# A change to a kernel

A Trainium2 kernel in Tile. Each change is traced through the code before it is run; then its result is given, and at the end why.

## The inputs

From the reference program:

~~~python
D_MODEL = 1024
BATCH = 1
SEQ = 128
DEPTH = 1
DEC_BATCH = 1
DEC_SEQ = 512
PAST_LEN = 128
GRID_W = 64
MLA_HEADS = 8
QK_NOPE = 128
QK_ROPE = 64
V_HEAD = 128
Q_LORA = 256
KV_LORA = 256
ROPE_BASE = 10000.0
ATTN_BLOCK = 128
SSD_HEADS = 16
SSD_HEADDIM = 64
SSD_INNER = SSD_HEADS * SSD_HEADDIM
SSD_GROUPS = 4
SSD_STATE = 64
SSD_CONV = 3
SSD_CHUNK = 128
SSD_CONV_DIM = SSD_INNER + 2 * SSD_GROUPS * SSD_STATE
D_FF = 2816
FFN_CONV = 3
EPS = 1e-6
IN_SPLITS = (Q_LORA, KV_LORA, QK_ROPE, SSD_INNER, SSD_INNER, SSD_GROUPS * SSD_STATE,
             SSD_GROUPS * SSD_STATE, 2 * SSD_HEADS, D_MODEL, D_MODEL)
IN_COLS = Q_LORA + KV_LORA + QK_ROPE + 2 * SSD_INNER + 2 * SSD_GROUPS * SSD_STATE + 2 * SSD_HEADS + 2 * D_MODEL
kernel_name = "hybrid_mla_ssd_convffn_diffusion_step"
~~~

The reference program's inputs, by name, type and shape:

~~~text
x_prompt: float32 [1, 128, 1024]
x_sample: float32 [1, 512, 1024]
c: float32 [1, 1024]
cache_ckv: float32 [1, 1, 128, 256]
cache_krope: float32 [1, 1, 128, 64]
state_ssd: float32 [1, 1, 2, 16, 64, 64]
c_ctx: float32 [1024]
w_ada: float32 [1, 1024, 6144]
b_ada: float32 [1, 6144]
norm_attn_g: float32 [1, 1024]
w_in: float32 [1, 1024, 5216]
q_norm_g: float32 [1, 256]
kv_norm_g: float32 [1, 256]
w_uq: float32 [1, 256, 1536]
w_ukv: float32 [1, 256, 2048]
w_o_mla: float32 [1, 1024, 1024]
ssd_conv_w: float32 [1, 3, 1536]
ssd_conv_b: float32 [1, 1536]
ssd_dt_bias: float32 [1, 2, 16]
ssd_A_log: float32 [1, 2, 16]
ssd_D: float32 [1, 16]
ssd_norm_g: float32 [1, 1024]
w_o_ssd: float32 [1, 1024, 1024]
w_out: float32 [1, 1024, 1024]
norm_ffn_g: float32 [1, 1024]
w_up: float32 [1, 1024, 5632]
ffn_conv_w: float32 [1, 3, 5632]
ffn_conv_b: float32 [1, 5632]
w_down: float32 [1, 2816, 1024]
final_norm_g: float32 [1024]
~~~

## The kernel

This version passes the check below.

~~~python
import math
from contextlib import ExitStack
import numpy as np
import concourse.bass as bass
import concourse.tile as tile
from concourse import mybir
from concourse._compat import with_exitstack
F32 = mybir.dt.float32
F32R = mybir.dt.float32r
AF = mybir.ActivationFunctionType
ALU = mybir.AluOpType
AX = mybir.AxisListType
D = 1024
NP = 128
NS = 512
T = NP + NS
CTX = 128
KD = D // 128
H = 8
HP = H // 2
SH = 16
NG = 4
NC = T // 128
DFF = 2816
NF = DFF // 128
HALF = 384
GRID_W = 64
EPS = 1e-6
RAW = 4
WARM = 40
WARM2 = 24
NR1 = 4
SCALE = 1.0 / math.sqrt(192)
L0 = 512 - HALF
V_GATT, V_GFFN, V_GFIN, V_BADA = 0, 8, 16, 24
V_GQ, V_GKV, V_GSSD, V_DSSD = 72, 74, 76, 84
V_CW, V_CB = 92, 128
V_FW, V_FB = 140, 272
V_DTB, V_ALOG, V_EPS, V_END = 316, 348, 380, 381
@with_exitstack
def trunk_kernel(ctx: ExitStack, tc: tile.TileContext, a: dict):
    nc = tc.nc
    PE, ACT, DVE, POOL = nc.tensor, nc.scalar, nc.vector, nc.gpsimd
    cp = ctx.enter_context(tc.tile_pool(name="cp", bufs=1))
    ws = ctx.enter_context(tc.tile_pool(name="ws", bufs=2))
    pg = ctx.enter_context(tc.tile_pool(name="pg", bufs=21))
    pp = ctx.enter_context(tc.tile_pool(name="pp", bufs=2, space=bass.MemoryType.PSUM))
    uid = [0]
    def nm(s):
        uid[0] += 1
        return f"{s}{uid[0]}"
    def page(dt=F32, pool=None):
        return (pool or pg).tile([128, T], dt, tag="pgr", name=nm("pg"))
    def stage():
        return pg.tile([128, T], F32, tag="stg", name=nm("st"), bufs=2)
    def big():
        return pp.tile([128, 1024], F32, tag="big", name=nm("big"), bufs=2)
    def small():
        return pp.tile([128, 512], F32, tag="sm", name=nm("sm"), bufs=4)
    def f(x):
        return x.bitcast(F32)
    def sub(eng, out, x, hi):
        eng.tensor_tensor(out, x, f(hi), ALU.subtract)
    def split(hi, lo, src, eng=None):
        ACT.copy(hi, src)
        sub(eng or DVE, lo, src, hi)
    wn = [0]
    def wpair(pool=None, bufs=2):
        p = pool or ws
        return (
            p.tile([128, 1024], F32R, tag="whi", name=nm("whi"), bufs=bufs),
            p.tile([128, 1024], F32R, tag="wlo", name=nm("wlo"), bufs=bufs),
        )
    def wload(src, n, eng=None, pair=None):
        raw = ws.tile([128, 1024], F32, tag="raw", name=nm("raw"), bufs=RAW)
        nc.sync.dma_start(raw[:, :n], src)
        hi, lo = pair or wpair()
        split(hi[:, :n], lo[:, :n], raw[:, :n], eng or POOL)
        return hi, lo
    def mm3(outs, hi, lo, rhs, first, last):
        plan = [(hi, rhs[0]), (hi, rhs[1]), (lo, rhs[0])]
        for i, (w, r) in enumerate(plan):
            for o, s in outs:
                PE.matmul(o, w, r[:, s], start=first and i == 0, stop=last and i == 2)
    def halves(ps):
        return [(ps[:, L0:512], slice(0, HALF)), (ps[:, 512 : 512 + T - HALF], slice(HALF, T))]
    def mid(ps):
        return ps[:, L0 : L0 + T]
    GROUPS = ((0, slice(0, NP)), (1, slice(NP, T)))
    cv = cp.tile([128, KD, 2], F32)
    nc.scalar.dma_start(cv, a["cvec"])
    vec = cp.tile([128, V_END], F32)
    nc.scalar.dma_start(vec, a["vecs"])
    cons = cp.tile([128, 6 * 128], F32)
    nc.scalar.dma_start(cons, a["consts"])
    ident, ones, le, ge, gt, lt = (cons[:, i * 128 : (i + 1) * 128] for i in range(6))
    gtr = cp.tile([128, 128], F32R)
    ACT.copy(gtr, gt)
    ltr = cp.tile([128, 128], F32R)
    ACT.copy(ltr, lt)
    eps = vec[:, V_EPS : V_EPS + 1]
    mod = cp.tile([128, 48, 2], F32)
    a1 = cp.tile([128, 8, 2], F32)
    a2 = cp.tile([128, 8, 2], F32)
    def sumsq(sqs, c):
        ps = small()
        for i in range((c.stop - c.start) // 128):
            o = c.start + i * 128
            for n, sq in enumerate(sqs):
                PE.matmul(ps[:, i : i + 1], sq[:, o : o + 128], ones[:, 0:1], start=n == 0, stop=n == len(sqs) - 1)
        return ps
    def rstd_cols(ps, n, nt):
        st = ws.tile([128, 8], F32, tag="rst", name=nm("rst"), bufs=2)[:, 0:nt]
        ACT.activation(st, ps[:, 0:nt], AF.Sqrt, bias=eps, scale=1.0 / n)
        DVE.reciprocal(st, st)
        return st
    def diag(dg, st):
        for i in range(st.shape[1]):
            DVE.tensor_scalar(dg[:, i * 128 : (i + 1) * 128], ident, st[:, i : i + 1], None, ALU.mult)
    def rstd_rows(ps, n, c):
        w = c.stop - c.start
        dg = ws.tile([128, HALF], F32, tag="dg", name=nm("dg"), bufs=1)[:, 0:w]
        diag(dg, rstd_cols(ps, n, w // 128))
        rp = small()[:, 0:w]
        PE.matmul(rp, ones, dg, start=True, stop=True)
        return rp
    dummy = cp.tile([128, 1], F32)
    def sqrt_table(x):
        ACT.activation(dummy, x[:, 0:1], AF.Sqrt)
    PARTS = (slice(0, HALF), slice(HALF, T))
    def rstd_full(sq, n, out, dg):
        st = rstd_cols(sumsq([sq], slice(0, T)), n, NC)
        diag(dg, st)
        for c in PARTS:
            rp = small()[:, 0 : c.stop - c.start]
            PE.matmul(rp, ones, dg[:, c], start=True, stop=True)
            ACT.copy(out[:, c], rp)
    def add_sq(acc, x, sq):
        ACT.activation(sq, x, AF.Square)
        if acc is not None:
            POOL.tensor_tensor(sq, sq, acc, ALU.add)
        return sq
    def ada_mm(js, raws=None):
        n = len(js)
        ps = small()
        for i, j in enumerate(js):
            raw = raws[i] if raws else ws.tile([128, 1024], F32, tag="raw", name=nm("raw"), bufs=RAW)
            nc.sync.dma_start(raw, a["w_ada"][j])
            for s in range(2):
                for g in range(4):
                    k = 2 * g + s
                    PE.matmul(
                        ps[32 * g : 32 * g + 32, i * 128 : (i + 1) * 128],
                        cs[:, k, :],
                        raw[:, k * 128 : (k + 1) * 128],
                        start=s == 0,
                        stop=s == 1,
                        tile_position=(0, 32 * g),
                    )
        sb = raw[:, 0 : n * 128]
        ACT.copy(sb, ps[:, 0 : n * 128])
        return ps, sb
    def ada_sum(js, ps, sb):
        n = len(js)
        pt = ps[:, 256 : 256 + n * 128]
        for i in range(n):
            c = slice(i * 128, (i + 1) * 128)
            PE.transpose(pt[:, c], sb[:, c], ident)
        st = ws.tile([128, 2, 2], F32, tag="adast", name=nm("adast"), bufs=2)
        DVE.tensor_reduce(st[:, 0:n, :], pt.rearrange("p (i g r) -> p i r g", g=4, r=32)[:, :, 0:2, :], AX.X, ALU.add)
        for i, j in enumerate(js):
            DVE.tensor_scalar(mod[:, j, :], st[:, i, :], vec[:, V_BADA + j : V_BADA + j + 1], None, ALU.add)
    def ada_rows(tiles, tile, nraw):
        crow = []
        for r in range(2):
            t = tile("crow", 2)
            nc.sync.dma_start(t, a["crow"][r : r + 1, :].to_broadcast([128, D]))
            ACT.activation(t, t, AF.Silu)
            crow.append(t)
        left = list(tiles)
        def step(after):
            j = left.pop(0)
            raw = tile("araw", nraw)
            nc.sync.dma_start(raw, a["w_adar"][j - 16])
            with tc.issue_after(after.ins):
                for r in range(2):
                    out = raw if r else tile("junk", 1)
                    DVE.scalar_tensor_tensor(out, raw, 1.0, crow[r], ALU.mult, ALU.mult, accum_out=mod[:, j, r : r + 1])
                DVE.tensor_scalar(mod[:, j, :], mod[:, j, :], vec[:, V_BADA + j : V_BADA + j + 1], None, ALU.add)
        return step
    def scale_col(out, sc, g):
        DVE.tensor_scalar(out, sc, 1.0, vec[:, g : g + 1], ALU.add, ALU.mult)
    def modulate(xn, acol, sh, hi, lo, eng):
        for r, s in GROUPS:
            DVE.tensor_scalar(xn[:, s], xn[:, s], acol[:, r : r + 1], sh[:, r : r + 1], ALU.mult, ALU.add)
        ACT.copy(hi, xn)
        sub(eng, lo, xn, hi)
    xn = []
    sqp = ctx.enter_context(ExitStack())
    tmp = sqp.enter_context(tc.tile_pool(name="tmp", bufs=3))
    warm = tmp.tile([128, 512], F32R, name="warm", bufs=1)
    DVE.memset(f(warm), 0.0)
    wps = small()
    def warm_up(n):
        for _ in range(n):
            PE.matmul(wps, warm[:, 0:128], warm, start=True, stop=True)
    warm_up(WARM)
    for k in range(KD):
        t = page()
        nc.sync.dma_start(t, a["xT"][k])
        xn.append(t)
    cs = cp.tile([128, KD, 32], F32)
    DVE.memset(cs, 0.0)
    ACT.activation(cs[:, :, 0:2], cv, AF.Silu)
    sqrt_table(vec[:, V_EPS : V_EPS + 1])
    parts = {}
    hT = []
    def ada_h(k):
        js = (8 + k, k)
        parts[k] = (js, *ada_mm(js, [tmp.tile([128, 1024], F32, tag="araw", name=nm("araw"), bufs=8) for _ in range(2)]))
    def ada_col(k):
        ada_sum(*parts.pop(k))
        scale_col(a1[:, k, :], mod[:, 8 + k, :], V_GATT + k)
    def make_h(k):
        (POOL if k in (3, 5) else DVE).tensor_tensor(xn[k], xn[k], r, ALU.mult)
        hi, lo = page(F32R), page(F32R)
        modulate(xn[k], a1[:, k, :], mod[:, k, :], hi, lo, POOL if k in (1, 3, 5) else DVE)
        hT.append((hi, lo))
    sqs = []
    for k in range(KD):
        sq = tmp.tile([128, T], F32, tag="sq", name=nm("sq"), bufs=5)
        ACT.activation(sq, xn[k], AF.Square)
        sqs.append(sq)
        if k == 3:
            POOL.tensor_tensor(sq, sq, sqs[2], ALU.add)
        elif k != 2 and k:
            DVE.tensor_tensor(sqs[0], sqs[0], sq, ALU.add)
        if k == 6:
            DVE.tensor_tensor(sqs[0], sqs[0], sqs[3], ALU.add)
    ada_h(0)
    ada_col(0)
    first = [(a["w_ckv"][0], 128), (a["w_ckv"][1], 128), (a["w_krdt"], 96)]
    first = [wload(src, KD * m, pair=wpair(tmp, 3), eng=POOL) + (m,) for i, (src, m) in enumerate(first)]
    r = tmp.tile([128, T], F32, tag="r", name="r0", bufs=2)
    rstd_full(sqs[0], D, r, tmp.tile([128, T], F32, tag="r", name="dg0", bufs=2))
    ada_h(1)
    ada_col(1)
    kv = [page(), page()]
    krdt = cp.tile([128, T], F32)
    outs3 = [halves(big()), halves(big()), [(small()[:, 0:HALF], slice(0, HALF)), (small()[:, 0 : T - HALF], slice(HALF, T))]]
    with tc.manual_schedule(engines={PE.engine, ACT.engine, DVE.engine}):
        make_h(0)
        make_h(1)
        warm_up(WARM2)
        for k in range(KD):
            if k < KD - 2:
                ada_h(k + 2)
            for (hi, lo, m), outs in zip(first, outs3):
                s = slice(k * m, (k + 1) * m)
                mm3([(o[:m], c) for o, c in outs], hi[:, s], lo[:, s], hT[k], k == 0, k == KD - 1)
            if k < KD - 2:
                ada_col(k + 2)
                make_h(k + 2)
    for dst, outs in zip(kv + [krdt[:96]], outs3):
        for o, c in outs:
            ACT.copy(dst[:, c], o[: dst.shape[0]])
    sqp.close()
    def proj(src, n=128, m=128):
        hi, lo = wload(src, KD * m)
        ps = big()
        for k in range(KD):
            s = slice(k * m, (k + 1) * m)
            outs = [(o[:m], c) for o, c in halves(ps)]
            mm3(outs, hi[:, s], lo[:, s], hT[k], k == 0, k == KD - 1)
        return ps
    scr = {}
    def spill(name, m, st):
        d = tc.dram_tile([128, T], F32, name=f"scr_{name}{m}")
        nc.sync.dma_start(d, st)
        scr[name, m] = d
    def gate_tile(name, m):
        ps = proj(a["w_" + name][m])
        st = stage()
        ACT.copy(st, mid(ps))
        spill(name, m, st)
    def conv(dst, p, w, b):
        ACT.activation(dst, p, AF.Identity, bias=vec[:, b : b + 1], scale=vec[:, w + 1 : w + 2])
        for lo_, hi_ in ((0, NP), (NP, T)):
            DVE.scalar_tensor_tensor(
                dst[:, lo_ + 1 : hi_], p[:, lo_ : hi_ - 1], vec[:, w : w + 1], dst[:, lo_ + 1 : hi_], ALU.mult, ALU.add
            )
            DVE.scalar_tensor_tensor(
                dst[:, lo_ : hi_ - 1], p[:, lo_ + 1 : hi_], vec[:, w + 2 : w + 3], dst[:, lo_ : hi_ - 1], ALU.mult, ALU.add
            )
    def xbc_tile(m):
        ps = proj(a["w_xbc"][m])
        t = stage()
        conv(t, mid(ps), V_CW + 3 * m, V_CB + m)
        spill("xbc", m, t)
    tiles = [lambda m=m: xbc_tile(m) for m in range(12)]
    tiles += [lambda m=m: gate_tile("gm", m) for m in range(8)]
    per_head = [[] for _ in range(H)]
    for n, fn in enumerate(tiles):
        per_head[n * H // len(tiles)].append(fn)
    att = ExitStack()
    ost = ExitStack()
    op = ost.enter_context(tc.tile_pool(name="op", bufs=8, side="right"))
    awk = ExitStack()
    ap = awk.enter_context(tc.tile_pool(name="ap", bufs=1))
    cos = ap.tile([128, NS], F32)
    nc.scalar.dma_start(cos, a["rope"][0])
    sin = ap.tile([128, NS], F32)
    nc.scalar.dma_start(sin, a["rope"][1])
    swap = [(i + 16) % 32 for i in range(32)]
    def rope(x, pool, n=128):
        sw = pool.tile([128, NS], F32, tag="sw", name=nm("sw"))
        xs = x[:n, NP:T]
        DVE.stream_shuffle(sw[:n], xs, swap)
        POOL.tensor_tensor(sw[:n], sw[:n], sin[:n], ALU.mult)
        DVE.tensor_tensor(xs, xs, cos[:n], ALU.mult)
        DVE.tensor_tensor(xs, xs, sw[:n], ALU.add)
    def normed(srcs, gcol, n):
        sqs = []
        for i, t in enumerate(srcs):
            sq = ap.tile([128, T], F32, tag="sq", name=nm("sq"), bufs=2)
            ACT.activation(sq, t, AF.Square)
            sqs.append(sq)
        for c in PARTS:
            rp = rstd_rows(sumsq(sqs, c), n, c)
            for i, t in enumerate(srcs):
                DVE.scalar_tensor_tensor(t[:, c], t[:, c], vec[:, gcol + i : gcol + i + 1], rp, ALU.mult, ALU.mult)
    cq = []
    for i in range(2):
        ps = proj(a["w_cq"][i])
        t = page()
        ACT.copy(t, mid(ps))
        cq.append(t)
    normed(kv, V_GKV, 256)
    KT = T + CTX
    ckv = []
    for i in range(2):
        nc.scalar.dma_start(a["out_ckv"][i], kv[i][:, 0:NP])
        hi = ap.tile([128, KT], F32R, name=nm("ckvh"))
        lo = ap.tile([128, KT], F32R, name=nm("ckvl"))
        split(hi[:, 0:T], lo[:, 0:T], kv[i])
        c = ap.tile([128, CTX], F32, tag="cctx", name=nm("cctx"))
        nc.scalar.dma_start(c, a["cckvT"][i])
        split(hi[:, T:KT], lo[:, T:KT], c)
        ckv.append((hi, lo))
    normed(cq, V_GQ, 256)
    cqs = []
    for i in range(2):
        hi = ap.tile([128, T], F32R, name=nm("cqh"))
        lo = ap.tile([128, T], F32R, name=nm("cql"))
        split(hi, lo, cq[i])
        cqs.append((hi, lo))
    nc.scalar.dma_start(a["out_kr"], krdt[0:64, 0:NP])
    kr = page()
    DVE.tensor_copy(kr[0:64], krdt[0:64])
    rope(kr, ap, 64)
    nc.scalar.dma_start(kr[64:128], kr[0:64])
    krc = ap.tile([128, CTX], F32, tag="cctx", name="krc")
    nc.scalar.dma_start(krc, a["ckrT"])
    krs = (ap.tile([128, KT], F32R, name="krh"), ap.tile([128, KT], F32R, name="krl"))
    split(krs[0][:, 0:T], krs[1][:, 0:T], kr)
    split(krs[0][:, T:KT], krs[1][:, T:KT], krc)
    oT = []
    def attend(q, qr, k, v, hh, qs, ks, out, ntile):
        nk = (ks.stop - ks.start) // 128
        probs = []
        rr = slice(64 * hh, 64 * hh + 64)
        for t in range(ntile):
            qc = slice(qs + 128 * t, qs + 128 * t + 128)
            w = min(nk * 128, 320)
            parts = []
            for n0 in range(0, nk * 128, w):
                ps = small()
                parts.append((ps[:, 0:w], slice(ks.start + n0, ks.start + n0 + w)))
            mm3(parts, q[0][:, qc], q[1][:, qc], k, True, False)
            for w_, k_, rows in ((qr, krs[0], slice(0, 128)), (qr, krs[1], rr)):
                for sv, sl in parts:
                    PE.matmul(sv, w_[rows, qc], k_[rows, sl], start=False, stop=k_ is krs[1])
            st = ap.tile([128, 8], F32, tag="st", name=nm("st"), bufs=6)
            n = len(parts)
            for i, (sv, _) in enumerate(parts):
                DVE.reduce_max(st[:, i : i + 1], sv, AX.X)
            DVE.tensor_scalar(st[:, 2:3], st[:, 0:1], st[:, n - 1 : n], -SCALE, ALU.max, ALU.mult)
            p = ap.tile([128, 640], F32, tag="p", name=nm("p"), bufs=4)
            pv = p[:, 0 : nk * 128]
            for i, (sv, _) in enumerate(parts):
                ACT.activation(
                    p[:, i * w : (i + 1) * w], sv, AF.Exp, bias=st[:, 2:3], scale=SCALE, accum_out=st[:, 4 + i : 5 + i]
                )
            if n == 2:
                DVE.tensor_tensor(st[:, 4:5], st[:, 4:5], st[:, 5:6], ALU.add)
            DVE.reciprocal(st[:, 3:4], st[:, 4:5])
            DVE.tensor_scalar(pv, pv, st[:, 3:4], None, ALU.mult)
            probs.append(p)
        n = 128 * ntile
        po = small()
        for kt in range(nk):
            pt = small()
            for t in range(ntile):
                PE.transpose(pt[:, t * 128 : (t + 1) * 128], probs[t][:, kt * 128 : (kt + 1) * 128], ident)
            ph = ap.tile([128, 512], F32R, tag="pth", name=nm("pth"), bufs=2)
            pl = ap.tile([128, 512], F32R, tag="ptl", name=nm("ptl"), bufs=2)
            split(ph[:, :n], pl[:, :n], pt[:, :n])
            vt = ks.start // 128 + kt
            vc = slice(128 * hh, 128 * hh + 128)
            mm3([(po[:, :n], slice(0, n))], v[0][:, vt, vc], v[1][:, vt, vc], (ph, pl), kt == 0, kt == nk - 1)
        ACT.copy(out, po[:, :n])
    def lowrank(wh, wl, off, src, n, evac):
        w = n // 2
        parts = [(small()[:, 0:w], slice(j * w, j * w + w)) for j in range(2)]
        for i in range(2):
            s = slice(off + 128 * i, off + 128 * i + 128)
            mm3(parts, wh[:, s], wl[:, s], src[i], i == 0, i == 1)
        for p, c in parts:
            evac(p, c)
    for fn in per_head[0]:
        fn()
    per_head[0] = []
    for hp in range(HP):
        uh, ul = wload(a["w_rv"][hp], 768, DVE)
        qrt = ap.tile([128, T], F32, tag="sq", name=nm("qrt"), bufs=2)
        lowrank(uh, ul, 0, cqs, T, lambda p, c: ACT.copy(qrt[:, c], p))
        rope(qrt, ap)
        qrd = ap.tile([128, T], F32, tag="sq", name=nm("qrd"), bufs=2)
        nc.sync.dma_start(qrd[64:128], qrt[0:64])
        nc.sync.dma_start(qrd[0:64], qrt[64:128])
        qrs = []
        for hh in range(2):
            qr = ap.tile([128, T], F32R, tag=f"qr{hh}", name=nm("qr"))
            own, dup = slice(64 * hh, 64 * hh + 64), slice(64 - 64 * hh, 128 - 64 * hh)
            ACT.copy(qr[own], qrt[own])
            ACT.copy(qr[dup], qrd[dup])
            sub(POOL, qr[dup], qrd[dup], qr[dup])
            qrs.append(qr)
        v = (
            ap.tile([128, 6, 256], F32R, tag="vh", name=nm("vh")),
            ap.tile([128, 6, 256], F32R, tag="vl", name=nm("vl")),
        )
        for t2 in range(3):
            ps = small()
            for j in range(2):
                tc_ = slice((2 * t2 + j) * 128, (2 * t2 + j + 1) * 128)
                for i in range(2):
                    s = slice(256 + 256 * i, 512 + 256 * i)
                    mm3([(ps[:, j * 256 : (j + 1) * 256], s)], ckv[i][0][:, tc_], ckv[i][1][:, tc_], (uh, ul), i == 0, i == 1)
            pv = ps.rearrange("p (j n) -> p j n", j=2)
            split(v[0][:, 2 * t2 : 2 * t2 + 2, :], v[1][:, 2 * t2 : 2 * t2 + 2, :], pv)
        for hh in range(2):
            h = 2 * hp + hh
            uh, ul = wload(a["w_qk"][h], 512, DVE)
            q = (ap.tile([128, T], F32R, tag="qh", name=nm("qh")), ap.tile([128, T], F32R, tag="ql", name=nm("ql")))
            lowrank(uh, ul, 0, cqs, T, lambda p, c: split(q[0][:, c], q[1][:, c], p))
            k = (ap.tile([128, KT], F32R, tag="kh", name=nm("kh")), ap.tile([128, KT], F32R, tag="kl", name=nm("kl")))
            lowrank(uh, ul, 256, ckv, KT, lambda p, c: split(k[0][:, c], k[1][:, c], p))
            o = page(F32, op)
            oT.append(o)
            attend(q, qrs[hh], k, v, hh, 0, slice(0, NP), o[:, 0:NP], 1)
            attend(q, qrs[hh], k, v, hh, NP, slice(NP, KT), o[:, NP:T], 4)
            for fn in per_head[h]:
                fn()
    awk.close()
    swk = ExitStack()
    sd = swk.enter_context(tc.tile_pool(name="sd", bufs=1))
    op2 = att.enter_context(tc.tile_pool(name="op2", bufs=16))
    for h in range(H):
        o = (page(F32R, op2), page(F32R, op2))
        split(o[0], o[1], oT[h])
        oT[h] = o
    ost.close()
    xst = ExitStack()
    xp = xst.enter_context(tc.tile_pool(name="xp", bufs=8, side="right"))
    ps = small()
    for c in range(NC):
        PE.transpose(ps[:, c * 96 : (c + 1) * 96], krdt[:96, c * 128 : (c + 1) * 128], ident[:96, :96])
    dtr = ps[:, 0 : NC * 96].rearrange("p (c n) -> p c n", c=NC)[:, :, 64:96]
    S3 = [128, NC, 32]
    dt = sd.tile(S3, F32)
    e1 = sd.tile(S3, F32)
    e2 = sd.tile(S3, F32)
    e3 = sd.tile(S3, F32)
    DVE.tensor_tensor(dt, dtr, vec[:, V_DTB : V_DTB + 32].unsqueeze(1).to_broadcast(S3), ALU.add)
    ACT.activation(e1, dt, AF.Abs)
    ACT.activation(e1, e1, AF.Exp, scale=-1.0)
    DVE.tensor_scalar(e2, e1, 2.0, None, ALU.add)
    DVE.reciprocal(e2, e2)
    DVE.tensor_tensor(e1, e1, e2, ALU.mult)
    DVE.tensor_tensor(e2, e1, e1, ALU.mult)
    DVE.tensor_scalar(e3, e2, 1.0 / 17, None, ALU.mult)
    for n in (15, 13, 11, 9, 7, 5, 3):
        DVE.scalar_tensor_tensor(e3, e3, 1.0 / n, e2, ALU.add, ALU.mult)
    DVE.scalar_tensor_tensor(e3, e3, 1.0, e1, ALU.add, ALU.mult)
    DVE.tensor_scalar(dt, dt, 0.0, None, ALU.max)
    DVE.scalar_tensor_tensor(dt, e3, 2.0, dt, ALU.mult, ALU.add)
    ea = sd.tile([128, 32], F32)
    ACT.activation(ea, vec[:, V_ALOG : V_ALOG + 32], AF.Exp)
    dA = sd.tile(S3, F32)
    DVE.scalar_tensor_tensor(dA, dt, -1.0, ea.unsqueeze(1).to_broadcast(S3), ALU.mult, ALU.mult)
    dAh = sd.tile(S3, F32R)
    dAl = sd.tile(S3, F32R)
    split(dAh, dAl, dA)
    ps = small()
    PE.matmul(ps[:, 0:80], le, dA[:, :, 0:16], start=True, stop=True)
    PE.matmul(ps[:, 80:160], ge, dA[:, :, 16:32], start=True, stop=True)
    PE.matmul(ps[:, 160:320], ones, dA.rearrange("p c n -> p (c n)"), start=True, stop=True)
    ac = sd.tile(S3, F32)
    for d in range(2):
        DVE.tensor_copy(ac[:, :, 16 * d : 16 * d + 16], ps[:, 80 * d : 80 * d + 80].rearrange("p (c n) -> p c n", c=NC))
    tot = ps[:, 160:320].rearrange("p (c n) -> p c n", c=NC)
    cdec = sd.tile(S3, F32)
    ACT.activation(cdec, tot, AF.Exp)
    wd = sd.tile(S3, F32)
    DVE.tensor_tensor(wd, tot, ac, ALU.subtract)
    ACT.activation(wd, wd, AF.Exp)
    DVE.tensor_tensor(wd, wd, dt, ALU.mult)
    ACT.activation(ac, ac, AF.Exp)
    eh = sd.tile([128, NC, 64], F32R)
    split(eh[:, :, 0:32], eh[:, :, 32:64], ac)
    ps = small()
    for c in range(4):
        PE.transpose(ps[:64, c * 128 : (c + 1) * 128], f(eh)[:, c + 1, :], ident)
    eT = sd.tile([64, NS], F32R)
    ACT.copy(eT, ps[:64, :])
    self_ = sd.tile([64, SH * 128], F32R, name="sel")
    for q4 in range(4):
        st = page()[:64, 0:512]
        nc.scalar.dma_start(st, a["sel"][:, q4 * 512 : (q4 + 1) * 512])
        DVE.tensor_copy(self_[:, q4 * 512 : (q4 + 1) * 512], st)
    mg = []
    ar = att.enter_context(tc.tile_pool(name="ar", bufs=1))
    ada_next = ada_rows((*range(16, 24), *range(40, 48)), lambda tag, bufs: ar.tile([128, D], F32, tag=tag, name=nm(tag), bufs=bufs), NR1)
    for m in range(8):
        g = page()
        nc.sync.dma_start(g, scr["gm", m])
        ACT.activation(g, g, AF.Sigmoid)
        hi, lo = wload(a["w_o_mla"][m], 1024)
        ps = big()
        for k in range(8):
            s = slice(k * 128, (k + 1) * 128)
            mm3(halves(ps), hi[:, s], lo[:, s], oT[k], k == 0, k == 7)
        t = page()
        ev = DVE.tensor_tensor(t, mid(ps), g, ALU.mult)
        d = tc.dram_tile([128, T], F32, name=f"scr_mg{m}")
        nc.sync.dma_start(d, t)
        mg.append(d)
        for _ in range(2):
            ada_next(ev)
    att.close()
    ssd = ExitStack()
    sp = swk.enter_context(tc.tile_pool(name="sp", bufs=1))
    def k2(dt=F32):
        return sp.tile([128, 512], dt, tag="k2", name=nm("k2"), bufs=9)
    xb = []
    for m in range(12):
        t = page(F32, xp) if m < 8 else sp.tile([128, T], F32, tag="bc", name=nm("bc"), bufs=4)
        nc.sync.dma_start(t, scr["xbc", m])
        ACT.activation(t, t, AF.Silu)
        xb.append(t)
    xtok = [sp.tile([128, D], F32, name=f"xtok{c}") for c in range(NC)]
    btok = [sp.tile([128, 256], F32, name=f"btok{c}") for c in range(NC)]
    for c in range(NC):
        cc = slice(c * 128, (c + 1) * 128)
        ps = small()
        for j in range(2):
            PE.transpose(ps[:, j * 128 : (j + 1) * 128], xb[8 + j][:, cc], ident)
        ACT.copy(btok[c], ps[:, 0:256])
        for m4 in range(2):
            ps = small()
            for j in range(4):
                PE.transpose(ps[:, j * 128 : (j + 1) * 128], xb[4 * m4 + j][:, cc], ident)
            ACT.copy(xtok[c][:, 512 * m4 : 512 * m4 + 512], ps)
    hf = [sp.tile([128, D], F32, name=f"hf{c}") for c in range(4)]
    nc.scalar.dma_start(hf[0][0:64], a["h0T"][0:64])
    nc.scalar.dma_start(hf[3][64:128], a["h0T"][64:128])
    for c in range(NC):
        for g in range(NG):
            if g % 2 == 0:
                ps = small()
            xw = k2().rearrange("p (d n) -> p d n", d=2)
            for d, eng in enumerate((DVE, POOL)):
                w = wd[:, c, 16 * d + 4 * g : 16 * d + 4 * g + 4].unsqueeze(2).to_broadcast([128, 4, 64])
                eng.tensor_tensor(
                    xw[:, d, :].rearrange("p (h n) -> p h n", h=4),
                    xtok[c][:, 256 * g : 256 * g + 256].rearrange("p (h n) -> p h n", h=4),
                    w,
                    ALU.mult,
                )
            for d in range(2):
                PE.matmul(
                    ps[64 * d : 64 * d + 64, 256 * (g % 2) : 256 * (g % 2) + 256],
                    btok[c][:, 64 * g : 64 * g + 64],
                    xw[:, d, :],
                    start=True,
                    stop=True,
                    tile_position=(0, 64 * d),
                )
            if g % 2 == 0:
                continue
            qc = slice(512 * (g // 2), 512 * (g // 2) + 512)
            if c == 0:
                st = k2()
                ACT.copy(st, ps)
                nc.sync.dma_start(a["out_ssd"][:, qc], st)
            if 0 < c < 4:
                ACT.copy(hf[c][0:64, qc], ps[0:64])
            if c > 1:
                ACT.copy(hf[c - 2][64:128, qc], ps[64:128])
    for s in range(3):
        for d, (i, o) in ((0, (s, s + 1)), (1, (3 - s, 2 - s))):
            rows = slice(64 * d, 64 * d + 64)
            for q2 in range(2):
                t = k2()
                hs = slice(8 * q2, 8 * q2 + 8)
                cs_ = slice(512 * q2, 512 * q2 + 512)
                dec = cdec[rows, i + 1, 16 * d : 16 * d + 16][:, hs].unsqueeze(2).to_broadcast([64, 8, 64])
                DVE.tensor_tensor(
                    t[rows].rearrange("p (h n) -> p h n", h=8),
                    hf[i][rows, cs_].rearrange("p (h n) -> p h n", h=8),
                    dec,
                    ALU.mult,
                )
                DVE.tensor_tensor(hf[o][rows, cs_], hf[o][rows, cs_], t[rows], ALU.add)
    for g in range(NG):
        rows = slice(64 * (g % 2), 64 * (g % 2) + 64)
        bT, cT = xb[8 + g // 2], xb[10 + g // 2]
        cd = page()
        for d in range(2):
            nc.sync.dma_start(cd[64 * d : 64 * d + 64, NP:T], cT[rows, NP:T])
        sl, su = page(), page()
        for c0, c1 in ((0, 1), (1, NC)):
            ps = small()
            for c in range(c0, c1):
                cc = slice(c * 128, (c + 1) * 128)
                PE.matmul(ps[:, (c - c0) * 128 : (c - c0 + 1) * 128], bT[rows, cc], cT[rows, cc], start=True, stop=True)
            n = c1 - c0
            for o, msk in ((sl, le), (su, ge)):
                DVE.tensor_tensor(
                    o[:, c0 * 128 : c1 * 128].rearrange("p (c n) -> p c n", c=n),
                    ps[:, 0 : n * 128].rearrange("p (c n) -> p c n", c=n),
                    msk.unsqueeze(1).to_broadcast([128, n, 128]),
                    ALU.mult,
                )
        W = []
        for c in range(NC):
            B4 = [128, 4, 128]
            def v4(t):
                return t.rearrange("p (h n) -> p h n", h=4)
            def hb(t, d):
                return t[:, c, 16 * d + 4 * g : 16 * d + 4 * g + 4].unsqueeze(2).to_broadcast(B4)
            def rb(t):
                return t.unsqueeze(1).to_broadcast(B4)
            zp = small()
            for i, (d, src, msk, lh) in enumerate(((0, dAh, le, gtr), (0, dAl, le, gtr), (1, dAh, ge, ltr), (1, dAl, ge, ltr))):
                t = k2(F32R)
                if i % 2:
                    for h in range(4):
                        col = 16 * d + 4 * g + h
                        ACT.activation(t[:, h * 128 : (h + 1) * 128], msk, AF.Copy, scale=f(src)[:, c, col : col + 1])
                else:
                    DVE.tensor_tensor(v4(t), rb(msk), hb(f(src), d), ALU.mult)
                PE.matmul(zp, lh, t, start=i == 0, stop=i == 3)
            e = k2()
            ACT.activation(e, zp, AF.Exp)
            w1, w2 = k2(), k2()
            cc = slice(c * 128, (c + 1) * 128)
            DVE.tensor_tensor(v4(w1), rb(sl[:, cc]), hb(dt, 0), ALU.mult)
            POOL.tensor_tensor(v4(w2), rb(su[:, cc]), hb(dt, 1), ALU.mult)
            POOL.tensor_tensor(w1, w1, w2, ALU.add)
            DVE.tensor_tensor(w1, w1, e, ALU.mult)
            W.append(w1)
        for pr in range(2):
            m = 2 * g + pr
            cse = []
            for hh in range(2):
                h = 2 * m + hh
                bp = small()
                PE.matmul(bp, self_[:, h * 128 : (h + 1) * 128], eT, start=True, stop=True)
                t = k2()
                DVE.tensor_tensor(t, bp, cd[:, NP:T], ALU.mult)
                cse.append(t)
            ps0, ps1 = small(), small()
            for c in range(NC):
                ps = ps1 if c else ps0
                oc = slice(max(c - 1, 0) * 128, max(c, 1) * 128)
                for hh in range(2):
                    h = 2 * m + hh
                    hr = slice(64 * hh, 64 * hh + 64)
                    hl = 2 * pr + hh
                    PE.matmul(
                        ps[hr, oc], xtok[c][:, h * 64 : h * 64 + 64], W[c][:, hl * 128 : hl * 128 + 128],
                        start=True, stop=c == 0, tile_position=(0, 64 * hh),
                    )
                if c:
                    for hh in range(2):
                        h = 2 * m + hh
                        hr = slice(64 * hh, 64 * hh + 64)
                        PE.matmul(
                            ps[hr, oc], hf[c - 1][:, h * 64 : h * 64 + 64], cse[hh][:, (c - 1) * 128 : c * 128],
                            start=False, stop=True, tile_position=(0, 64 * hh),
                        )
            dcol = vec[:, V_DSSD + m : V_DSSD + m + 1]
            for pv, cc in ((ps0[:, 0:NP], slice(0, NP)), (ps1, slice(NP, T))):
                DVE.scalar_tensor_tensor(xb[m][:, cc], xb[m][:, cc], dcol, pv, ALU.mult, ALU.add)
    for m in range(8):
        gate_tile("z", m)
    for m in range(8):
        gate_tile("gs", m)
    swk.close()
    yp = ssd.enter_context(tc.tile_pool(name="yp", bufs=16))
    ys = []
    acc = None
    for m in range(8):
        zt = page()
        nc.sync.dma_start(zt, scr["z", m])
        ACT.activation(zt, zt, AF.Silu)
        y = xb[m]
        DVE.tensor_tensor(y, y, zt, ALU.mult)
        acc = add_sq(acc, y, zt)
        hi, lo = page(F32R, yp), page(F32R, yp)
        gc = vec[:, V_GSSD + m : V_GSSD + m + 1]
        ACT.activation(hi, y, AF.Identity, scale=gc)
        DVE.scalar_tensor_tensor(lo, y, gc, f(hi), ALU.mult, ALU.subtract)
        ys.append((hi, lo))
    rs = page()
    rstd_full(acc, D, rs, page())
    xst.close()
    mst = ExitStack()
    mp = mst.enter_context(tc.tile_pool(name="mp", bufs=16, side="right"))
    mer = []
    sxs = ExitStack()
    sx = sxs.enter_context(tc.tile_pool(name="sx", bufs=1, side="right"))
    ada_next = ada_rows(range(24, 40), lambda tag, bufs: sx.tile([128, D], F32, tag=tag, name=nm(tag), bufs=bufs), 2)
    for m in range(8):
        g = page()
        nc.sync.dma_start(g, scr["gs", m])
        ACT.activation(g, g, AF.Sigmoid)
        POOL.tensor_tensor(g, g, rs, ALU.mult)
        t = page()
        nc.sync.dma_start(t, mg[m])
        whi, wlo = wload(a["w_o_ssd"][m], 1024)
        ps = big()
        for k in range(8):
            s = slice(k * 128, (k + 1) * 128)
            mm3(halves(ps), whi[:, s], wlo[:, s], ys[k], k == 0, k == 7)
        DVE.tensor_tensor(g, mid(ps), g, ALU.mult)
        ev = DVE.tensor_tensor(t, t, g, ALU.add)
        hi, lo = page(F32R, mp), page(F32R, mp)
        split(hi, lo, t)
        mer.append((hi, lo))
        ada_next(ev)
    def residual(dst, ps, gcol, src, cols):
        for r, g in GROUPS:
            lo_, hi_ = max(g.start, cols.start), min(g.stop, cols.stop)
            if lo_ < hi_:
                ins = DVE.scalar_tensor_tensor(
                    dst[:, lo_:hi_], ps[:, lo_ - cols.start : hi_ - cols.start], mod[:, gcol, r : r + 1], src[:, lo_:hi_], ALU.mult, ALU.add
                )
        return ins
    KEEP = 3
    def norm_part(acc, sq, c):
        return rstd_rows(sumsq([acc, sq], c), D, c)
    ssd.close()
    hold = ExitStack()
    hp_ = hold.enter_context(tc.tile_pool(name="hold", bufs=1))
    x1, x1d = [], []
    todo = []
    def out_part(m, w, x, sq, c, ps=None):
        ps = (small() if ps is None else ps)[:, 0 : c.stop - c.start]
        for k in range(8):
            s = slice(k * 128, (k + 1) * 128)
            mm3([(ps, c)], w[0][:, s], w[1][:, s], mer[k], k == 0, k == 7)
        ev = residual(x, ps, 16 + m, x, c)
        ACT.activation(sq[:, c], x[:, c], AF.Square)
        return ev
    acc = page()
    for m in range(8):
        x = hp_.tile([128, T], F32, tag="x1", name=nm("x1"), bufs=8)
        nc.sync.dma_start(x, a["xT"][m])
        keep = m >= 8 - KEEP
        w = wload(a["w_out"][m], 1024, pair=wpair(hp_, KEEP) if keep else None)
        sq = acc if m == 0 else page()
        ev = out_part(m, w, x, sq, PARTS[0])
        if keep:
            todo.append((m, w, x, sq))
        else:
            out_part(m, w, x, sq, PARTS[1])
        if m == 2:
            sqrt_table(sq)
        if 0 < m < 7:
            cc = PARTS[0] if keep else slice(0, T)
            POOL.tensor_tensor(acc[:, cc], acc[:, cc], sq[:, cc], ALU.add)
        ada_next(ev)
        scale_col(a2[:, m, :], mod[:, 32 + m, :], V_GFFN + m)
        x1.append(x)
        x1d.append(tc.dram_tile([128, T], F32, name=f"scr_x{m}"))
    h2 = [(page(F32R), page(F32R)) for _ in range(KD)]
    def h2_part(c):
        rp = norm_part(acc, todo[-1][3], c)
        for k in range(KD):
            nc.sync.dma_start(x1d[k][:, c], x1[k][:, c])
            DVE.tensor_tensor(x1[k][:, c], x1[k][:, c], rp, ALU.mult)
            for r, g in GROUPS:
                lo_, hi_ = max(g.start, c.start), min(g.stop, c.stop)
                if lo_ < hi_:
                    xs = x1[k][:, lo_:hi_]
                    DVE.tensor_scalar(xs, xs, a2[:, k, r : r + 1], mod[:, 24 + k, r : r + 1], ALU.mult, ALU.add)
            hi, lo = h2[k]
            ACT.copy(hi[:, c], x1[k][:, c])
            sub(POOL if k % 2 else DVE, lo[:, c], x1[k][:, c], hi[:, c])
    ahead = [big(), big(), small()]
    h2_part(PARTS[0])
    for (m, w, x, sq), ps in zip(todo, ahead):
        out_part(m, w, x, sq, PARTS[1], ps)
        if m < 7:
            POOL.tensor_tensor(acc[:, PARTS[1]], acc[:, PARTS[1]], sq[:, PARTS[1]], ALU.add)
    w = wload(a["w_up"][2], 1024, pair=wpair(hp_, KEEP))
    early = page()
    def early_part(c):
        ps = small()[:, 0 : c.stop - c.start]
        for k in range(8):
            s = slice(k * 128, (k + 1) * 128)
            mm3([(ps, c)], w[0][:, s], w[1][:, s], h2[k], k == 0, k == 7)
        ACT.copy(early[:, c], ps)
    early_part(PARTS[0])
    h2_part(PARTS[1])
    early_part(PARTS[1])
    hold.close()
    sxs.close()
    mst.close()
    fl = ctx.enter_context(tc.tile_pool(name="fl", bufs=28))
    fr = ctx.enter_context(tc.tile_pool(name="fr", bufs=14, side="right"))
    act = []
    for i in range(NF):
        us = []
        for j in range(2):
            if i == 1 and j == 0:
                p = early
            else:
                whi, wlo = wload(a["w_up"][2 * i + j], 1024)
                ps = big()
                p = mid(ps)
                for outs in [[o] for o in halves(ps)] if i == 0 else [halves(ps)]:
                    for k in range(8):
                        s = slice(k * 128, (k + 1) * 128)
                        mm3(outs, whi[:, s], wlo[:, s], h2[k], k == 0, k == 7)
            u = stage() if j else page()
            conv(u, p, V_FW + 3 * (2 * i + j), V_FB + 2 * i + j)
            us.append(u)
        ACT.activation(us[0], us[0], AF.Silu)
        DVE.tensor_tensor(us[0], us[0], us[1], ALU.mult)
        fp = fl if i < 14 else fr if i < 21 else pg
        hi, lo = page(F32R, fp), page(F32R, fp)
        split(hi, lo, us[0])
        act.append((hi, lo))
    x2 = []
    acc = page()
    for m in range(8):
        x = page()
        nc.sync.dma_start(x, x1d[m])
        last = m == 7
        wts = []
        step = 5 if last else 8
        for k0 in range(0, NF, step):
            n = min(step, NF - k0)
            pair = (page(F32R), page(F32R)) if last else None
            wts += [(k0, n, wload(a["w_down"][m][:, k0 * 128 : (k0 + n) * 128], n * 128, pair=pair))]
            if not last:
                if k0 == 0:
                    ps = big()
                outs = halves(ps)
                hi, lo = wts[-1][2]
                for k in range(n):
                    s = slice(k * 128, (k + 1) * 128)
                    mm3(outs, hi[:, s], lo[:, s], act[k0 + k], k0 + k == 0, k0 + k == NF - 1)
        sq = acc if m == 0 else stage()
        if not last:
            residual(x, mid(ps), 40 + m, x, slice(0, T))
            ACT.activation(sq, x, AF.Square)
            if m == 5:
                sqrt_table(sq)
            if m:
                POOL.tensor_tensor(acc, acc, sq, ALU.add)
        x2.append(x)
    x = x2[7]
    for c, ps in zip(PARTS, (small(), big())):
        ps = ps[:, 0 : c.stop - c.start]
        for k0, n, (hi, lo) in wts:
            for k in range(n):
                s = slice(k * 128, (k + 1) * 128)
                mm3([(ps, c)], hi[:, s], lo[:, s], act[k0 + k], k0 + k == 0, k0 + k == NF - 1)
        residual(x, ps, 47, x, c)
        ACT.activation(sq[:, c], x[:, c], AF.Square)
        rp = norm_part(acc, sq, c)
        for m in range(8):
            g = vec[:, V_GFIN + m : V_GFIN + m + 1]
            DVE.scalar_tensor_tensor(x2[m][:, c], x2[m][:, c], g, rp, ALU.mult, ALU.mult)
            nc.sync.dma_start(a["out_y"][m][:, c], x2[m][:, c])
def _consts():
    k = np.arange(128)[:, None]
    i = np.arange(128)[None, :]
    cons = [k == i, np.ones((128, 128), bool), k <= i, k >= i, k > i, k < i]
    cons = np.concatenate([c.astype(np.float32) for c in cons], axis=1)
    r = np.arange(64)[:, None, None]
    h = np.arange(SH)[None, :, None]
    p = np.arange(128)[None, None, :]
    sel = ((r % 32) == h + 16 * (p >= 64)).astype(np.float32).reshape(64, SH * 128)
    n = 16
    t = np.arange(NS)
    inv = np.float32(10000.0) ** (-np.arange(n, dtype=np.float32) / np.float32(n))
    ang = np.stack([(t // GRID_W).astype(np.float32)[None, :] * inv[:, None], (t % GRID_W).astype(np.float32)[None, :] * inv[:, None]])
    ang = np.broadcast_to(ang[None, :, None], (2, 2, 2, n, NS))
    sign = np.array([-1.0, 1.0], np.float32)[None, None, :, None, None]
    cos = np.cos(ang).astype(np.float32).reshape(128, NS)
    sin = (np.sin(ang) * sign).astype(np.float32).reshape(128, NS)
    return cons, sel, np.stack([cos, sin])
def _layout(i):
    f32 = np.float32
    def cols(w, idx=None):
        kk, m = w.shape
        return np.ascontiguousarray(w.reshape(kk // 128, 128, m // 128, 128).transpose(2, 1, 0, 3)).reshape(m // 128, 128, kk)
    def vcol(v):
        return np.asarray(v).reshape(-1, 128).T
    w_in = np.asarray(i["w_in"])[0]
    o = np.cumsum([0, 256, 256, 64, 1024, 1024, 256, 256, 32, 1024, 1024])
    part = [w_in[:, o[j] : o[j + 1]] for j in range(10)]
    cq, ckv, kr, z, xs, bm, cm, dt, gm, gs = part
    krdt = np.concatenate([kr, dt], axis=1)
    d = {}
    d["w_krdt"] = np.ascontiguousarray(krdt.reshape(8, 128, 96).transpose(1, 0, 2)).reshape(128, 768)
    d["w_cq"], d["w_ckv"], d["w_z"], d["w_gm"], d["w_gs"] = (cols(t) for t in (cq, ckv, z, gm, gs))
    d["w_xbc"] = cols(np.concatenate([xs, bm, cm], axis=1))
    w_ada = np.asarray(i["w_ada"])[0]
    d["w_ada"] = cols(np.ascontiguousarray(w_ada[:, : 2 * D]))
    d["w_adar"] = np.ascontiguousarray(w_ada[:, 2 * D :].T).reshape(32, 128, D)
    d["crow"] = np.ascontiguousarray(np.concatenate([np.asarray(i["c_ctx"]).reshape(1, D), np.asarray(i["c"])], axis=0))
    for n in ("w_o_mla", "w_o_ssd", "w_out", "w_down"):
        d[n] = cols(np.asarray(i[n])[0])
    up = np.asarray(i["w_up"])[0].reshape(D, 2, NF, 128).transpose(0, 2, 1, 3).reshape(D, 2 * DFF)
    d["w_up"] = cols(up)
    uq = np.asarray(i["w_uq"])[0].reshape(2, 128, H, 192)
    ukv = np.asarray(i["w_ukv"])[0].reshape(2, 128, H, 256)
    def kt(w, n):
        return w.transpose(2, 1, 0, 3).reshape(-1, 128, 2 * n)
    d["w_qk"] = np.ascontiguousarray(np.concatenate([kt(uq[..., :128], 128), kt(ukv[..., :128], 128)], axis=-1))
    rope_w = kt(np.ascontiguousarray(uq[..., 128:]).reshape(2, 128, HP, 128), 128)
    v_w = kt(np.ascontiguousarray(ukv[..., 128:]).reshape(2, 128, HP, 256), 256)
    d["w_rv"] = np.ascontiguousarray(np.concatenate([rope_w, v_w], axis=-1))
    x = np.concatenate([np.asarray(i["x_prompt"])[0], np.asarray(i["x_sample"])[0]], axis=0)
    d["xT"] = np.ascontiguousarray(x.T).reshape(8, 128, T)
    d["cvec"] = np.ascontiguousarray(
        np.stack([np.asarray(i["c_ctx"]), np.asarray(i["c"])[0]], axis=-1).reshape(8, 128, 2).transpose(1, 0, 2)
    )
    d["cckvT"] = np.ascontiguousarray(np.asarray(i["cache_ckv"])[0, 0].T).reshape(2, 128, CTX)
    ck = np.asarray(i["cache_krope"])[0, 0].T
    d["ckrT"] = np.ascontiguousarray(np.concatenate([ck, ck], axis=0))
    d["h0T"] = np.ascontiguousarray(np.asarray(i["state_ssd"])[0, 0].transpose(0, 3, 1, 2)).reshape(128, D)
    def rep(v):
        return np.broadcast_to(np.asarray(v).reshape(1, 32), (128, 32))
    def taps(w, perm=lambda t: t):
        return np.stack([vcol(perm(w[j])) for j in range(3)], axis=-1).reshape(128, -1)
    def il(v):
        return v.reshape(2, NF, 128).transpose(1, 0, 2).reshape(-1)
    vecs = [
        vcol(i["norm_attn_g"]), vcol(i["norm_ffn_g"]), vcol(i["final_norm_g"]), vcol(i["b_ada"]),
        vcol(i["q_norm_g"]), vcol(i["kv_norm_g"]), vcol(i["ssd_norm_g"]),
        vcol(np.repeat(np.asarray(i["ssd_D"])[0], 64)),
        taps(np.asarray(i["ssd_conv_w"])[0]), vcol(i["ssd_conv_b"]),
        taps(np.asarray(i["ffn_conv_w"])[0], il), vcol(il(np.asarray(i["ffn_conv_b"])[0])),
        rep(i["ssd_dt_bias"]), rep(i["ssd_A_log"]), np.full((128, 1), EPS, f32),
    ]
    d["vecs"] = np.ascontiguousarray(np.concatenate(vecs, axis=1))
    d["consts"], d["sel"], d["rope"] = _consts()
    return d
_OUTS = {
    "out_y": (8, 128, T),
    "out_ckv": (2, 128, NP),
    "out_kr": (64, NP),
    "out_ssd": (128, D),
}
def kernel(**inputs):
    import concourse.bacc as _bacc
    import concourse.tile as _tile
    from concourse.bass_utils import run_bass_kernel_spmd as _run
    arrays = _layout(inputs)
    nc = _bacc.Bacc("TRN2", target_bir_lowering=False, num_devices=1)
    aps = {n: nc.dram_tensor(n, v.shape, F32, kind="ExternalInput").ap() for n, v in arrays.items()}
    for n, s in _OUTS.items():
        aps[n] = nc.dram_tensor(n, s, F32, kind="ExternalOutput").ap()
    with _tile.TileContext(nc) as tc:
        trunk_kernel(tc, aps)
    res = _run(nc, [arrays], core_ids=[0]).results[0]
    y = np.ascontiguousarray(np.asarray(res["out_y"]).reshape(D, T).T)
    ckv = np.ascontiguousarray(np.asarray(res["out_ckv"]).reshape(256, NP).T)
    kr = np.ascontiguousarray(np.asarray(res["out_kr"]).T)
    st = np.asarray(res["out_ssd"]).reshape(2, 64, SH, 64).transpose(0, 2, 3, 1)
    return (
        np.ascontiguousarray(y[:NP])[None],
        np.ascontiguousarray(y[NP:])[None],
        ckv[None, None],
        kr[None, None],
        np.ascontiguousarray(st)[None, None],
    )
~~~

## The check

Each version is built for the chip and then run in the instruction-level simulator with its race detector on. The run must end, and the outputs must be finite and agree with the reference within bounds. A version can fail by a data race, a semaphore race, a deadlock, NaN or inf, wrong values, a read of memory that it has not written, or a refusal by the build. The simulator fills memory that was never written with NaN and refuses most reads of bytes that still belong to an earlier tile. Tile gives a tile its slot at its first write; tiles of one tag take their slots in the order in which the code first writes them, while other ready work may be reordered; a deadlock over slots is found when the kernel is built.

## Change 1, to the kernel above

~~~diff
--- before.py
+++ after.py
@@ -265,8 +265,8 @@
         for o, c in outs:
             ACT.copy(dst[:, c], o[: dst.shape[0]])
     sqp.close()
-    def proj(src, n=128, m=128):
-        hi, lo = wload(src, KD * m)
+    def proj(src, pair=None, m=128):
+        hi, lo = wload(src, KD * m, pair=pair)
         ps = big()
         for k in range(KD):
             s = slice(k * m, (k + 1) * m)
@@ -278,8 +278,8 @@
         d = tc.dram_tile([128, T], F32, name=f"scr_{name}{m}")
         nc.sync.dma_start(d, st)
         scr[name, m] = d
-    def gate_tile(name, m):
-        ps = proj(a["w_" + name][m])
+    def gate_tile(name, m, pair=None):
+        ps = proj(a["w_" + name][m], pair)
         st = stage()
         ACT.copy(st, mid(ps))
         spill(name, m, st)
@@ -552,7 +552,7 @@
     ssd = ExitStack()
     sp = swk.enter_context(tc.tile_pool(name="sp", bufs=1))
     def k2(dt=F32):
-        return sp.tile([128, 512], dt, tag="k2", name=nm("k2"), bufs=9)
+        return sp.tile([128, 512], dt, tag="k2", name=nm("k2"), bufs=5)
     xb = []
     for m in range(12):
         t = page(F32, xp) if m < 8 else sp.tile([128, T], F32, tag="bc", name=nm("bc"), bufs=4)
@@ -705,9 +705,9 @@
             for pv, cc in ((ps0[:, 0:NP], slice(0, NP)), (ps1, slice(NP, T))):
                 DVE.scalar_tensor_tensor(xb[m][:, cc], xb[m][:, cc], dcol, pv, ALU.mult, ALU.add)
     for m in range(8):
-        gate_tile("z", m)
+        gate_tile("z", m, wpair(sp, 1) if m % 2 == 1 else None)
     for m in range(8):
-        gate_tile("gs", m)
+        gate_tile("gs", m, wpair(sp, 1) if m % 2 == 0 else None)
     swk.close()
     yp = ssd.enter_context(tc.tile_pool(name="yp", bufs=16))
     ys = []
~~~

### Trace

1. The diff, in order.
 - `proj(src, pair=None, m=128)`: the unused `n` becomes `pair`, passed on to `wload(src, KD * m, pair=pair)`.
 - `gate_tile(name, m, pair=None)`: forwards `pair` to `proj`.
 - `k2`: tag "k2" in pool `sp`, `[128, 512]` of 4 bytes, goes from `bufs=9` to `bufs=5`.
 - z loop: odd `m` takes `wpair(sp, 1)`, new tags "whi" and "wlo" in `sp`, one slot each.
 - gs loop: even `m` takes the same pair.

2. Arguments. The calls of `proj` are `proj(a["w_cq"][i])`, `proj(a["w_xbc"][m])` and the one in `gate_tile`. None passes `n` or `m` by position, so none lands in `pair` by accident. `gate_tile("gm", m)` in the lambdas keeps `pair=None`. In `wload`, `hi, lo = pair or wpair()` sees a tuple of two tiles, which is truthy. Each tile is `[128, 1024]` F32R, and `KD * m` = 8 * 128 = 1024, so the shape fits exactly.

3. Space in `sp`. Slots removed: 4 * 512 * 4 = 8192 bytes per partition. Slots added: "whi" 1 * 4096 plus "wlo" 1 * 4096 = 8192. The change is 0 bytes, so the total of the passing kernel is unchanged and the build has no new reason to run out of space.

4. The new weight pairs. Written by `split`: `ACT.copy(hi, src)` and a POOL subtract into lo, both before the matmuls that read them. Order of users of the one slot: z1, z3, z5, z7, gs0, gs2, gs4, gs6. z3's write must follow z1's last matmul; z1's matmuls depend only on its own pair, `hT` and a "big" slot with two buffers, released by `ACT.copy(st, mid(ps))`. Nothing in z1 waits for z3. Both tiles are used up before `swk.close()`. This part closes.

5. Now `k2` with 5 slots, first user: the chunk state loop. `xw = k2()` is written by DVE and POOL, read by two matmuls, then free. At c == 0 a `st = k2()` is copied and stored by DMA. None of these tiles is held over further allocations, so 5 slots serve it.

6. Second user: the recurrence `for s in range(3)`. `t = k2()` is written, then read by the following add. One slot at a time is enough.

7. Third user: the `W` loop, for g = 0, c = 0..4 (`NC` = 640 / 128 = 5). Per chunk the first writes come in this order: four `t`, `e`, `w1`, `w2`, seven tiles. Each `t` ends at its `PE.matmul(zp, lh, t, ...)`. `w2` ends at `POOL.tensor_tensor(w1, w1, w2, ALU.add)`. `e` ends at `DVE.tensor_tensor(w1, w1, e, ALU.mult)`. `w1` goes into `W` and is read only in `for pr in range(2)`, for both pr values. How many slots are left at each trip?
 - c = 0: none held, 5 free. `e`, `w1`, `w2` take 3.
 - c = 1: W[0] held, 4 free. Fits.
 - c = 2: W[0], W[1] held, 3 free. The four `t` cycle through them, then `e`, `w1`, `w2` take exactly 3. Fits.
 - c = 3: W[0..2] held, 2 free. The `t` tiles pass through. `e` takes one on `ACT.activation(e, zp, AF.Exp)`, `w1` takes the other on its first multiply. `w2` has no slot.

8. Can a slot come free for `w2` at c = 3? `e` is released after `DVE.tensor_tensor(w1, w1, e, ALU.mult)`. That instruction reads `w1` after the POOL add, and the add reads `w2`. So `w2` waits for `e`'s release, which waits for `w2`. `w1` itself lives on in `W`.

9. Could reordering free W[0] early? Its last readers are the pr = 1 matmuls, `W[c][:, hl * 128 : ...]` with c = 0 and hl = 2, 3. They write a PSUM tile `ps0` of tag "sm". Tiles of one tag are first written in code order, and the c = 4 `zp = small()` precedes that `ps0`. The c = 4 `zp` needs its `t` tiles of tag "k2", which come after the blocked `w2`. The pr readers therefore cannot run first. W[1] and W[2] are held in the same way.

10. With the old 9 slots, c = 4 held 4 tiles plus `e`, `w1`, `w2`, 7 in all, and the pr loop held 5 W tiles plus two `cse`, again 7. So 9 left room. With 5, even past c = 3, five W tiles would leave no slot for `t = k2()` of `cse`, whose product feeds matmuls in the same pr trip. The shortage is structural and independent of timing.

11. Races or stale data: slot reuse waits for releases, so the shortage shows as a wait, not as an overwrite. The new pair has no read ahead of its write.

12. Weighing: one fault found, certain on every schedule. At g = 0, c = 3, `w2` needs a sixth "k2" slot while W[0..2], `e` and `w1` hold all five. Space, arguments and the `sp` weight pairs hold. The forecast is a cyclic slot wait that the build should find while it schedules, before any value is computed.

Verdict before the run: it deadlocks (chance of passing: 2 in 100).

### Result

The version deadlocked.

~~~text
DeadlockException: Deadlock detected!
Tile k2907_5403 (needed by I-5405, InstTensorTensor from kernel.py::670) is waiting for a slot of tag 'k2' of pool 'sp' (bufs=5); all of that tag's slots are held by k2882_5321, k2890_5348, k2898_5375, k2905_5400, k2906_5402.
Tile whi1234_7345 (needed by I-7347, InstTensorCopy from kernel.py::65) is waiting for a slot of tag 'whi' of pool 'ws' (bufs=2); all of that tag's slots are held by whi1214_7199, whi1224_7272.
Tile raw1273_7635 (needed by I-7636, InstDMACopy from kernel.py::76) is waiting for a slot of tag 'raw' of pool 'ws' (bufs=4); all of that tag's slots are held by raw1233_7343, raw1243_7416, raw1253_7489, raw1263_7562.
If the tiles on a line above must be live at the same time, raise bufs= for their tag or give some of them another tag.
  line 992, in kernel: with _tile.TileContext(nc) as tc:
~~~

## Trying a fix

Steps 7 and 8 found it: k2907_5403 is `w2`; k2882_5321, k2890_5348 and k2898_5375 are W[0..2], k2905_5400 `e`, k2906_5402 `w1`. The `ws` lines are stalled later weights. `bufs=5` needs restoring; `hf`, dead before the gates, can lend the pairs its space.

~~~diff
--- before.py
+++ after.py
@@ -553,5 +553,5 @@
     sp = swk.enter_context(tc.tile_pool(name="sp", bufs=1))
     def k2(dt=F32):
-        return sp.tile([128, 512], dt, tag="k2", name=nm("k2"), bufs=5)
+        return sp.tile([128, 512], dt, tag="k2", name=nm("k2"), bufs=9)
     xb = []
     for m in range(12):
@@ -573,5 +573,5 @@
                 PE.transpose(ps[:, j * 128 : (j + 1) * 128], xb[4 * m4 + j][:, cc], ident)
             ACT.copy(xtok[c][:, 512 * m4 : 512 * m4 + 512], ps)
-    hf = [sp.tile([128, D], F32, name=f"hf{c}") for c in range(4)]
+    hf = [sp.tile([128, D], F32, tag=("whi", "wlo")[c // 2], name=f"hf{c}", bufs=2) for c in range(4)]
     nc.scalar.dma_start(hf[0][0:64], a["h0T"][0:64])
     nc.scalar.dma_start(hf[3][64:128], a["h0T"][64:128])
@@ -706,7 +706,7 @@
                 DVE.scalar_tensor_tensor(xb[m][:, cc], xb[m][:, cc], dcol, pv, ALU.mult, ALU.add)
     for m in range(8):
-        gate_tile("z", m, wpair(sp, 1) if m % 2 == 1 else None)
+        gate_tile("z", m, wpair(sp, 2) if m % 2 == 1 else None)
     for m in range(8):
-        gate_tile("gs", m, wpair(sp, 1) if m % 2 == 0 else None)
+        gate_tile("gs", m, wpair(sp, 2) if m % 2 == 0 else None)
     swk.close()
     yp = ssd.enter_context(tc.tile_pool(name="yp", bufs=16))
~~~

Nine `k2` slots cover the peak of seven. The four `hf` tiles fill two "whi" and two "wlo" slots of 4096 bytes, so `sp` keeps the passing kernel's total. The new risk is the shared tags: z1's pair waits for the last `hf` matmuls, but these need no gate's weights, "raw" slot or "big" tile, so no cycle should form. Mixed F32 and F32R in one tag already occurs in `page`. Chance of passing: 90 in 100.

The patched version passed the check.

The run confirms that the slot wait is gone and that the shared "whi" and "wlo" slots build and give right values; nothing ran on a chip. The patch cures the fault for the check and keeps the extra pairs, now two slots per tag. It gives up the cut of `k2`, and z1's weight split must now wait for `hf`'s last matmuls. Where the text before the patch says "`bufs=5` needs restoring", step 10 counts seven; nine was not shown necessary.

## Why change 1 failed

A tag needs as many slots as its tiles that must be live together, and that peak can lie in a later user than the first. It follows from Tile giving a slot at the first write and holding it until the last use. The earlier passing kernel had the same `W` loop, and its nine `k2` slots covered the peak of seven.

On a chip. The build stops while the instructions are being ordered, so no program exists and nothing reaches a chip.

The trace in hindsight. The forecast was right, and by the right cause: steps 7 and 8 decided it, and the message prints the five holders and the waiter they predicted. Recounting gives 4 + 3 = 7 and 5 + 2 = 7 for step 10, and 8192 bytes removed against 8192 added for step 3. The one-slot pair of step 4 does not appear in the message and was not run to the end; the patched version ran it with two slots per tag, shared with `hf`.

To carry over. When a change lowers `bufs` of a tag, count at every user of the tag the tiles held across loop trips, add those temporaries of a trip that must be live at the same time, and compare the peak with the new number.
